# A change to a kernel

A Trainium2 kernel in Tile. Each change is traced through the code before it is run; then its result is given, and at the end why.

## The inputs

From the reference program:

~~~python
D_MODEL = 1024
BATCH = 1
SEQ = 256
DEPTH = 2
HEAD_DIM = D_MODEL // 16
DIL_GROUPS = ((128, 1), (512, 4), (2048, 16))
DIL_HEADS_PER_GROUP = 4
DIL_HEADS = len(DIL_GROUPS) * DIL_HEADS_PER_GROUP
DIL_WIDTH = DIL_HEADS * HEAD_DIM
DIL_OUT = DIL_HEADS_PER_GROUP * HEAD_DIM
DIL_BLOCK = 128
SB_HEADS = 8
SB_WIDTH = SB_HEADS * HEAD_DIM
SB_BLOCK = 128
CONV_CH = D_MODEL // 2
CONV_WIDTH = 31
N_BRANCH = 3
IN_SPLITS = (3 * DIL_WIDTH, 3 * DIL_WIDTH + 3 * SB_WIDTH, 3 * DIL_WIDTH + 3 * SB_WIDTH + 2 * CONV_CH)
IN_COLS = IN_SPLITS[-1] + N_BRANCH * D_MODEL
D_FF = ((8 * D_MODEL // 3 + 127) // 128) * 128
N_EXPERTS = 8
TOP_K = 2
D_FF_EXPERT = D_FF
MOE_BLOCK = 256
N_DENSE = (DEPTH + 1) // 2
N_MOE = DEPTH // 2
EPS = 1e-6
ALIBI_MAX_BIAS = 8.0
kernel_name = 'hybrid_dilated_stickbreak_conformer_moe'
_drawn_inputs = setup_inputs
def setup_inputs(seed: int = 0) -> dict:
    key = jax.random.key(seed)
    ks = jax.random.split(key, 22)
    L = DEPTH
    def nrm(k, shape, scale):
        return jax.random.normal(k, shape, jnp.float32) * scale
    def gain(k, shape):
        return 1.0 + 0.02 * jax.random.normal(k, shape, jnp.float32)
    return {
        'x': nrm(ks[0], (BATCH, SEQ, D_MODEL), 1.0),
        'attn_norm_g': gain(ks[1], (L, D_MODEL)),
        'w_in': nrm(ks[2], (L, D_MODEL, IN_COLS), D_MODEL ** -0.5),
        'q_norm_g': gain(ks[3], (L, HEAD_DIM)),
        'k_norm_g': gain(ks[4], (L, HEAD_DIM)),
        'conv_w': nrm(ks[5], (L, CONV_WIDTH, CONV_CH), CONV_WIDTH ** -0.5),
        'conv_b': nrm(ks[6], (L, CONV_CH), 0.02),
        'conv_norm_g': gain(ks[7], (L, CONV_CH)),
        'conv_norm_b': nrm(ks[8], (L, CONV_CH), 0.02),
        'w_branch_a': nrm(ks[9], (L, DIL_OUT, D_MODEL), DIL_OUT ** -0.5),
        'w_branch_b': nrm(ks[10], (L, SB_WIDTH, D_MODEL), SB_WIDTH ** -0.5),
        'w_branch_c': nrm(ks[11], (L, CONV_CH, D_MODEL), CONV_CH ** -0.5),
        'w_out': nrm(ks[12], (L, D_MODEL, D_MODEL), D_MODEL ** -0.5),
        'ffn_norm_g': gain(ks[13], (L, D_MODEL)),
        'w_ffn_gate': nrm(ks[14], (N_DENSE, D_MODEL, D_FF), D_MODEL ** -0.5),
        'w_ffn_up': nrm(ks[15], (N_DENSE, D_MODEL, D_FF), D_MODEL ** -0.5),
        'w_ffn_down': nrm(ks[16], (N_DENSE, D_FF, D_MODEL), D_FF ** -0.5),
        'w_router': nrm(ks[17], (N_MOE, D_MODEL, N_EXPERTS), D_MODEL ** -0.5),
        'b_router': nrm(ks[18], (N_MOE, N_EXPERTS), 0.01),
        'w_exp_gate': nrm(ks[19], (N_MOE, N_EXPERTS, D_MODEL, D_FF_EXPERT), D_MODEL ** -0.5),
        'w_exp_up': nrm(ks[20], (N_MOE, N_EXPERTS, D_MODEL, D_FF_EXPERT), D_MODEL ** -0.5),
        'w_exp_down': nrm(ks[21], (N_MOE, N_EXPERTS, D_FF_EXPERT, D_MODEL), D_FF_EXPERT ** -0.5),
    }
def setup_inputs(seed=0):
    import zlib
    import numpy as np
    out = dict(_drawn_inputs(seed))
    spreads = {}
    factors = {'q_norm_g': 3.214, 'k_norm_g': 3.967, 'conv_norm_b': 3.302, 'conv_norm_g': 2.882}
    for name, (base, spread) in spreads.items():
        noise = np.random.default_rng([zlib.crc32(name.encode()), seed]).standard_normal(out[name].shape)
        drawn = base * np.exp(spread * noise) if base else spread * noise
        out[name] = jnp.asarray(drawn.astype(out[name].dtype))
    for name, factor in factors.items():
        out[name] = (out[name] * factor).astype(out[name].dtype)
    return out
~~~

## The kernel

This version passes the check below.

~~~python
from contextlib import ExitStack
import concourse.bass as bass
import concourse.tile as tile
from concourse import mybir
from concourse._compat import with_exitstack
F32 = mybir.dt.float32
F32R = mybir.dt.float32r
I32 = mybir.dt.int32
U32 = mybir.dt.uint32
AF = mybir.ActivationFunctionType
ALU = mybir.AluOpType
AX = mybir.AxisListType
P = 128
D = 1024
S = 256
TT = S // P
KT = D // P
L = 2
HD = 64
NG = 3
HPG = 4
NHA = NG * HPG
NHB = 8
CCH = 512
CT = CCH // P
TAPS = 31
DFF = 2816
FT = DFF // P
NE = 8
EPS = 1e-6
RAW_BUFS = 5
PART_BUFS = 4
SLABS = 19
MORE_BUFS = 6
AHEAD = 3
POOL_EVERY = 1000000
MOE_SLABS = 10
CONV_DVE = 2
COL_QK_A = 0
COL_V_A = 1536
COL_Q_B = 2304
COL_K_B = 2816
COL_V_B = 3328
COL_U_VAL = 3840
COL_U_GATE = 4352
COL_GATES = 4864
DIL = (1, 4, 16)
REACH = (128, 512, 2048)
BIG = 1e30
C_ID = 0
C_TRI = C_ID + P
C_ONE = C_TRI + P
C_IOTA = C_ONE + P
C_DIST = C_IOTA + S
C_SBM = C_DIST + NG * S
C_COLS = C_SBM + P
R_AG = 0
R_FG = R_AG + L * KT
R_NG = R_FG + L * KT
R_NB = R_NG + L * CT
R_CB = R_NB + L * CT
R_QG = R_CB + L * CT
R_KG = R_QG + L
R_TAP = R_KG + L
R_WR = R_TAP + L * TAPS * CT
R_BR = R_WR + KT * NE
R_COLS = R_BR + NE
def _constants():
    import numpy as np
    c = np.zeros((P, C_COLS), np.float32)
    c[:, C_ID:C_ID + P] = np.eye(P, dtype=np.float32)
    p = np.arange(P)[:, None]
    k = np.arange(S)[None, :]
    for g in range(NG):
        dist = p + P - k
        ok = (dist >= 0) & (dist % DIL[g] == 0) & (dist <= REACH[g])
        c[:, C_DIST + g * S:C_DIST + (g + 1) * S] = np.where(ok, dist, BIG * 100)
    kk = np.arange(P)[None, :]
    c[:, C_SBM:C_SBM + P] = np.where(kk < p, 0.0, -BIG)
    c[:, C_TRI:C_TRI + P] = (p < kk).astype(np.float32)
    c[:, C_ONE:C_ONE + P] = 1.0
    c[:, C_IOTA:C_IOTA + S] = k
    return c
def _columns(h):
    import numpy as np
    def chan(a):
        return a.reshape(-1, P).T
    parts = [chan(h["attn_norm_g"]), chan(h["ffn_norm_g"]), chan(h["conv_norm_g"]), chan(h["conv_norm_b"]),
             chan(h["conv_b"]), np.concatenate([h["q_norm_g"].T] * 2), np.concatenate([h["k_norm_g"].T] * 2),
             chan(h["conv_w"]),
             h["w_router"][0].reshape(KT, P, NE).transpose(1, 0, 2).reshape(P, KT * NE),
             np.broadcast_to(h["b_router"], (P, NE))]
    return np.ascontiguousarray(np.concatenate(parts, axis=1))
class _Stream:
    UNIT = 1024
    def __init__(self, tc, raw_pool, part_pool, ahead):
        self.tc = tc
        self.nc = tc.nc
        self.raw_pool = raw_pool
        self.part_pool = part_pool
        self.ahead = ahead
        self.plan = []
        self.units = []
        self.raws = {}
        self.more_pool = None
        self.hold = None
        self.pin = 0
        self.turn = -1
        self.made = 0
        self.used = 0
    def raw_tile(self, shape):
        n = RAW_BUFS + (MORE_BUFS if self.more_pool else 0)
        self.turn = (self.turn + 1) % n
        pool = self.raw_pool if self.turn < RAW_BUFS else self.more_pool
        return pool.tile(shape, F32, tag="raw", name="raw")
    def add(self, key, srcs, kn, n):
        ci = len(self.plan)
        self.plan.append((srcs, kn, n))
        ku = self.UNIT // n
        for u in range(kn // ku):
            self.units.append((key, ci, u, ku, n))
    def _make(self):
        nc = self.nc
        key, ci, u, ku, n = self.units[self.made]
        self.made += 1
        srcs, kn, _ = self.plan[ci]
        if ci not in self.raws:
            raw = self.raw_tile([P, kn * n])
            view = raw.rearrange("p (k n) -> p k n", n=n)
            c = 0
            for src in srcs:
                w = src.shape[-1]
                nc.sync.dma_start(view[:, :, c:c + w], src)
                c += w
            self.raws = {ci: raw}
        part = self.raws[ci][:, u * self.UNIT:(u + 1) * self.UNIT]
        hi = self.part_pool.tile([P, self.UNIT], F32R, tag="hi", name="hi")
        lo = self.part_pool.tile([P, self.UNIT], F32R, tag="lo", name="lo")
        ins = [nc.scalar.activation(hi, part, AF.Copy),
               (nc.gpsimd if self.made % POOL_EVERY == 0 else nc.vector).tensor_tensor(
                   lo, part, hi.bitcast(F32), op=ALU.subtract)]
        if self.pin:
            self.pin -= 1
            for i in ins:
                self.tc.keep_in_program_order(i)
        return (key, hi.rearrange("p (k n) -> p k n", n=n), lo.rearrange("p (k n) -> p k n", n=n))
    def start(self):
        self.queue = []
        self._fill()
    def _fill(self):
        while (self.made < len(self.units) and self.made - self.used < self.ahead
               and self.units[self.made][0] != self.hold):
            self.queue.append(self._make())
    def next(self, key):
        if not self.queue:
            self.queue.append(self._make())
        k, hi, lo = self.queue.pop(0)
        assert k == key, (k, key)
        self.used += 1
        self._fill()
        return hi, lo
@with_exitstack
def tile_kernel(ctx, tc, x, w_in, w_branch_a, w_branch_b, w_branch_c, w_out, ffn_norm_g, w_ffn_gate,
                w_ffn_up, w_ffn_down, w_exp_gate, w_exp_up, w_exp_down, columns, consts, out, dbg=None):
    nc = tc.nc
    dbg = dbg or {}
    pe, act, dve, pool = nc.tensor, nc.scalar, nc.vector, nc.gpsimd
    cst = ctx.enter_context(tc.tile_pool(name="cst", bufs=1))
    raw_pool = ctx.enter_context(tc.tile_pool(name="raw", bufs=RAW_BUFS))
    part_pool = ctx.enter_context(tc.tile_pool(name="part", bufs=PART_BUFS))
    hp = ctx.enter_context(tc.tile_pool(name="hp", bufs=1))
    small = ctx.enter_context(tc.tile_pool(name="small", bufs=4))
    dense = ExitStack()
    slab = dense.enter_context(tc.tile_pool(name="slab", bufs=SLABS))
    work = dense.enter_context(tc.tile_pool(name="work", bufs=2))
    ps_mm = ctx.enter_context(tc.tile_pool(name="ps_mm", bufs=4, space=bass.MemoryType.PSUM))
    ps_ax = ctx.enter_context(tc.tile_pool(name="ps_ax", bufs=4, space=bass.MemoryType.PSUM))
    def mm_bank(name):
        return ps_mm.tile([P, 512], F32, tag="mm", name=name)
    def ax_bank(name):
        return ps_ax.tile([P, 512], F32, tag="ax", name=name)
    def T(shape, name, dt=F32):
        return slab.tile(shape, dt, tag="T", name=name)
    def tA(shape, name, dt=F32):
        return work.tile(shape, dt, tag="tA", name=name, bufs=2)
    def tB(shape, name, dt=F32):
        return work.tile(shape, dt, tag="tB", name=name, bufs=4)
    def tC(shape, name, dt=F32):
        return work.tile(shape, dt, tag="tC", name=name, bufs=3)
    def dump(name, ap):
        if name in dbg:
            nc.sync.dma_start(dbg[name], ap)
    con = cst.tile([P, C_DIST], F32, name="con")
    att = work.tile([P, C_COLS - C_DIST], F32, tag="att", name="att", bufs=1)
    cols = cst.tile([P, R_COLS], F32, name="cols")
    xs = [cst.tile([P, D], F32, name=f"x{t}") for t in range(TT)]
    nc.scalar.dma_start(con[:, :P], consts[:, :P])
    for t in range(TT):
        nc.sync.dma_start(xs[t], x[0, t * P:(t + 1) * P, :])
    nc.scalar.dma_start(cols, columns)
    nc.scalar.dma_start(con[:, P:], consts[:, P:C_DIST])
    nc.scalar.dma_start(att, consts[:, C_DIST:])
    ident = con[:, C_ID:C_ID + P]
    ones = con[:, C_ONE:C_ONE + P]
    half = cst.tile([P, 16], F32, name="half")
    pool.memset(half, -0.5)
    zero = cst.tile([P, 1], F32, name="zero")
    pool.memset(zero, 0.0)
    wr = cols[:, R_WR:R_WR + KT * NE].rearrange("p (k e) -> p k e", e=NE)
    brow = cols[:, R_BR:R_BR + NE]
    def col(r):
        return cols[:, r:r + 1]
    ws = _Stream(tc, raw_pool, part_pool, ahead=AHEAD)
    def k_tiles(w, k0, kn, c0, n):
        return w[k0 * P:(k0 + kn) * P, c0:c0 + n].rearrange("(k p) n -> p k n", p=P)
    def plan_proj(key, ws_c0, n):
        kn = 2 * _Stream.UNIT // (n * len(ws_c0))
        for k0 in range(0, KT, kn):
            ws.add(key, [k_tiles(w, k0, kn, c0, n) for w, c0 in ws_c0], kn, n * len(ws_c0))
    def plan_rows(key, w, k):
        for k0 in range(0, k, 2):
            ws.add(key, [k_tiles(w, k0, 2, 0, D)], 2, D)
    def plan_swiglu(key, wg, wu, wd, by_half):
        for c in range(0, DFF - 256, 512):
            plan_proj(key + "_g", [(wg, c)], 512)
            plan_proj(key + "_u", [(wu, c)], 512)
        plan_proj(key + "_gu", [(wg, DFF - 256), (wu, DFF - 256)], 256)
        if by_half:
            for h in range(2):
                for k0 in range(0, FT, 4):
                    kn = min(4, FT - k0)
                    ws.add(key + "_dh", [k_tiles(wd, k0, kn, h * 512, 512)], kn, 512)
        else:
            plan_rows(key + "_d", wd, FT)
    FFC = [(c, min(512, DFF - c)) for c in range(0, DFF, 512)]
    GATE_ORDER = (0, 2, 1)
    for l in range(L):
        for c in range(3):
            plan_proj("qk_a", [(w_in[l], COL_QK_A + 512 * c)], 512)
        plan_proj("v_a", [(w_in[l], COL_V_A)], 512)
        plan_proj("v_a", [(w_in[l], COL_V_A + 512)], 256)
        plan_proj("u_g", [(w_in[l], COL_U_GATE)], 512)
        plan_proj("u_v", [(w_in[l], COL_U_VAL)], 512)
        plan_proj("q_b", [(w_in[l], COL_Q_B)], 512)
        plan_proj("k_b", [(w_in[l], COL_K_B)], 512)
        plan_proj("v_b", [(w_in[l], COL_V_B)], 512)
        for i in GATE_ORDER:
            for c in range(2):
                plan_proj("gate", [(w_in[l], COL_GATES + i * D + c * 512)], 512)
        plan_rows("br", w_branch_a[l], 2)
        plan_rows("br", w_branch_c[l], 4)
        plan_rows("br", w_branch_b[l], 4)
        plan_rows("w_out", w_out[l], 8)
        if l == 0:
            plan_swiglu("f", w_ffn_gate[0], w_ffn_up[0], w_ffn_down[0], False)
    def plan_experts():
        for e in range(NE):
            plan_swiglu("e", w_exp_gate[0, e], w_exp_up[0, e], w_exp_down[0, e], e == NE - 1)
    plan_experts()
    def mm3(dst, ahi, alo, whi, wlo, first, last):
        pe.matmul(dst, ahi, whi, start=first, stop=False)
        pe.matmul(dst, alo, whi, start=False, stop=False)
        pe.matmul(dst, ahi, wlo, start=False, stop=last)
    side = {"pe": [], "conv": [], "rate": 0}
    def later(ticks, fn):
        side["pe"].append([ticks, fn])
    def tick():
        for _ in range(side["rate"]):
            if side["conv"]:
                side["conv"].pop(0)()
        due = [e for e in side["pe"] if e[0] <= 1]
        side["pe"] = [[n - 1, f] for n, f in side["pe"] if n > 1]
        for _, f in due:
            f()
    def flush():
        while side["pe"] or side["conv"]:
            tick()
    def project(key, hhi, hlo, n, banks, w=P, off=0):
        nk = KT
        k = 0
        while k < nk:
            whi, wlo = ws.next(key)
            for j in range(whi.shape[1]):
                for t, b in enumerate(banks):
                    s = slice(off + t * w, off + (t + 1) * w)
                    mm3(b[:, :n], hhi[:, k + j, s], hlo[:, k + j, s], whi[:, j, :], wlo[:, j, :],
                        k + j == 0, k + j == nk - 1)
            k += whi.shape[1]
            tick()
    def row_product(key, nk, lhs, nt, banks, half_major=False):
        k = 0
        while k < nk:
            un = [ws.next(key) for _ in range(2)]
            order = ([(t, h) for h in range(2) for t in range(nt)] if half_major
                     else [(t, h) for t in range(nt) for h in range(2)])
            for t, h in order:
                for j, (whi, wlo) in enumerate(un):
                    ahi, alo = lhs(k + j, t)
                    mm3(banks[t][h], ahi, alo, whi[:, 0, h * 512:(h + 1) * 512],
                        wlo[:, 0, h * 512:(h + 1) * 512], k + j == 0, k + j == nk - 1)
            k += 2
            tick()
    def split_evac(hi, lo, src, scale=None):
        if scale is None:
            act.activation(hi, src, AF.Copy)
            dve.tensor_tensor(lo, src, hi.bitcast(F32), op=ALU.subtract)
        else:
            act.activation(hi, src, AF.Copy, scale=scale)
            dve.scalar_tensor_tensor(lo, src, scale, hi.bitcast(F32), op0=ALU.mult, op1=ALU.subtract)
    def square_sum(rs, t):
        act.activation(T([P, D], "junk"), xs[t], AF.Square, accum_out=rs[:, t:t + 1])
    def rstd_of(rs):
        dve.tensor_scalar(rs, rs, 1.0 / D, EPS, op0=ALU.mult, op1=ALU.add)
        pool.tensor_tensor(rs, rs, half[:, :TT], op=ALU.pow)
    def rms_rstd(name):
        rs = small.tile([P, TT], F32, tag="rstd", name=name, bufs=2)
        for t in range(TT):
            square_sum(rs, t)
        rstd_of(rs)
        return rs
    def gained_transpose(g_row):
        hi = hp.tile([P, KT, S], F32R, tag="hhi", name="hhi")
        lo = hp.tile([P, KT, S], F32R, tag="hlo", name="hlo")
        for kp in range(KT // 2):
            b = ax_bank("xT")
            for j in range(2):
                k = 2 * kp + j
                for t in range(TT):
                    pe.transpose(b[:, j * S + t * P:j * S + (t + 1) * P], xs[t][:, k * P:(k + 1) * P], ident)
            for j in range(2):
                k = 2 * kp + j
                split_evac(hi[:, k, :], lo[:, k, :], b[:, j * S:(j + 1) * S], col(g_row + k))
        return hi, lo
    def head_T(nat, name, scale):
        tl = T([P, 4, S], name)
        for pp in range(2):
            b = ax_bank("hT")
            for j in range(2):
                c = 2 * pp + j
                for t in range(TT):
                    pe.transpose(b[:, j * S + t * P:j * S + (t + 1) * P], nat[:, t, c * P:(c + 1) * P], ident)
            for j in range(2):
                c = 2 * pp + j
                sc = scale(c)
                src = b[:, j * S:(j + 1) * S]
                if sc is None:
                    act.activation(tl[:, c, :], src, AF.Copy)
                else:
                    act.activation(tl[:, c, :], src, AF.Copy, scale=sc)
        return tl
    def natural(banks, rs, n, name):
        tl = T([P, TT, n], name)
        for t in range(TT):
            act.activation(tl[:, t, :], banks[t][:, :n], AF.Copy, scale=rs[:, t:t + 1])
        return tl
    def mixer(l):
        hhi, hlo = gained_transpose(R_AG + l * KT)
        rs = rms_rstd("rs")
        qg = cst.tile([P, 1], F32, name=f"qg{l}")
        dve.tensor_scalar(qg, col(R_QG + l), 1.0 / 8.0, None, op0=ALU.mult)
        kg = col(R_KG + l)
        qkT = [None] * 3
        for c in range(3):
            bk = [mm_bank("qk") for _ in range(TT)]
            project("qk_a", hhi, hlo, 512, bk)
            nat = natural(bk, rs, 512, "qkn")
            sq = T([P, TT, 512], "qksq")
            ss = small.tile([P, TT, 8], F32, tag="qkss", name="qkss")
            for t in range(TT):
                dve.tensor_tensor(sq[:, t, :], nat[:, t, :], nat[:, t, :], op=ALU.mult)
                dve.tensor_reduce(ss[:, t, :], sq[:, t, :].rearrange("p (h c) -> p h c", c=HD),
                                  axis=AX.X, op=ALU.add)
            dve.tensor_scalar(ss, ss, 1.0 / HD, EPS, op0=ALU.mult, op1=ALU.add)
            ssf = ss.rearrange("p t h -> p (t h)")
            pool.tensor_tensor(ssf, ssf, half[:, :TT * 8], op=ALU.pow)
            for t in range(TT):
                v = nat[:, t, :].rearrange("p (h c) -> p h c", c=HD)
                dve.tensor_tensor(v, v, ss[:, t, :].unsqueeze(2).to_broadcast([P, 8, HD]), op=ALU.mult)
            def qk_T(c=c, nat=nat):
                qkT[c] = head_T(nat, "qkT", lambda j: qg if 4 * c + j < NHA // 2 else kg)
            later(5, qk_T)
        va = []
        for n in (512, 256):
            bk = [mm_bank("va") for _ in range(TT)]
            project("v_a", hhi, hlo, n, bk)
            va.append(natural(bk, rs, n, "va"))
        def qk_head(which, h):
            pi = which * (NHA // 2) + h // 2
            return qkT[pi // 4][(h % 2) * HD:(h % 2 + 1) * HD, pi % 4, :]
        def v_head(h, t):
            return va[0][:, t, h * HD:(h + 1) * HD] if h < 8 else va[1][:, t, (h - 8) * HD:(h - 7) * HD]
        def dilated(j0, qt):
            nk = (qt + 1) * P
            per = 2 if qt else 3
            scs = [tA([P, NG, nk], "sc") for _ in range(2)]
            for g0 in range(0, NG, per):
                gs = range(g0, min(NG, g0 + per))
                bs = [ax_bank("sps") for _ in range(2)]
                for g in gs:
                    for e in range(2):
                        h = g * HPG + j0 + e
                        pe.matmul(bs[e][:, (g - g0) * nk:(g - g0 + 1) * nk],
                                  qk_head(0, h)[:, qt * P:(qt + 1) * P], qk_head(1, h)[:, :nk],
                                  start=True, stop=True)
                for e in range(2):
                    for g in gs:
                        h = g * HPG + j0 + e
                        slope = 2.0 ** (-8.0 * (h + 1) / NHA)
                        dist = att[:, (g + 1) * S - nk:(g + 1) * S]
                        dve.scalar_tensor_tensor(scs[e][:, g, :], dist, -slope,
                                                 bs[e][:, (g - g0) * nk:(g - g0 + 1) * nk],
                                                 op0=ALU.mult, op1=ALU.add)
            for e in range(2):
                nm = small.tile([P, 1], F32, tag="nm", name="nm")
                dve.tensor_reduce(nm, scs[e].rearrange("p g k -> p (g k)"), axis=AX.X, op=ALU.max, negate=True)
                den = small.tile([P, 1], F32, tag="den", name="den")
                act.activation(scs[e], scs[e], AF.Exp, bias=nm, accum_out=den)
                dve.reciprocal(den, den)
                dve.tensor_scalar(scs[e], scs[e], den, None, op0=ALU.mult)
            later(2, lambda: dilated_pT(j0, qt, scs))
        pts = {}
        def dilated_pT(j0, qt, scs):
            for e in range(2):
                if qt == 0:
                    pts[e, 0] = T([P, NG, S], "pt0")
                else:
                    pts[e, 1] = tB([P, NG, P], "pt1")
                for kt in range(qt + 1):
                    b = ax_bank("pT")
                    for g in range(NG):
                        pe.transpose(b[:, g * P:(g + 1) * P], scs[e][:, g, kt * P:(kt + 1) * P], ident)
                    dst = pts[e, 1] if kt else pts[e, 0][:, :, qt * P:(qt + 1) * P]
                    act.copy(dst, b[:, :NG * P].rearrange("p (g q) -> p g q", q=P))
            if qt == 1:
                got = dict(pts)
                later(1, lambda: dilated_pv(j0, got))
        oaT = [tC([P, 2, S], "oaThi", F32R), tC([P, 2, S], "oaTlo", F32R)]
        def dilated_pv(j0, pts):
            o = ax_bank("pv")
            for g in range(NG):
                for kt in range(2):
                    for e in range(2):
                        pe.matmul(o[e * HD:(e + 1) * HD, kt * P:S], v_head(g * HPG + j0 + e, kt),
                                  pts[e, kt][:, g, :], start=g == 0 and kt == 0, stop=g == NG - 1 and kt == 1)
            split_evac(oaT[0][:, j0 // 2, :], oaT[1][:, j0 // 2, :], o[:, :S])
        for i in range(4):
            later(2 + 3 * i, lambda i=i: dilated(2 * (i // 2), i % 2))
        bk = [mm_bank("ug") for _ in range(TT)]
        project("u_g", hhi, hlo, 512, bk)
        ug = T([P, TT, 512], "ug")
        for t in range(TT):
            act.activation(ug[:, t, :], bk[t], AF.Sigmoid, scale=rs[:, t:t + 1])
        bk = [mm_bank("uv") for _ in range(TT)]
        project("u_v", hhi, hlo, 512, bk)
        for t in range(TT):
            dve.scalar_tensor_tensor(ug[:, t, :], bk[t], rs[:, t:t + 1], ug[:, t, :],
                                     op0=ALU.mult, op1=ALU.mult)
        uT = T([P, CT, S], "uT")
        acc = T([P, CT, S], "acc")
        def u_transpose():
            for cp in range(CT // 2):
                b = ax_bank("uTp")
                for j in range(2):
                    for t in range(TT):
                        c = 2 * cp + j
                        pe.transpose(b[:, j * S + t * P:j * S + (t + 1) * P], ug[:, t, c * P:(c + 1) * P], ident)
                act.activation(uT[:, 2 * cp:2 * cp + 2, :], b.rearrange("p (c s) -> p c s", s=S), AF.Copy)
        def conv_tap(c, t):
            w = col(R_TAP + (l * TAPS + t) * CT + c)
            lag = TAPS - 1 - t
            if lag == 0:
                dve.tensor_scalar(acc[:, c, :], uT[:, c, :], w, col(R_CB + l * CT + c),
                                  op0=ALU.mult, op1=ALU.add)
            elif c < CONV_DVE:
                dve.scalar_tensor_tensor(acc[:, c, lag:], uT[:, c, :S - lag], w, acc[:, c, lag:],
                                         op0=ALU.mult, op1=ALU.add)
            else:
                tm = work.tile([P, S], F32, tag="tap", name="tap", bufs=4)
                act.activation(tm[:, :S - lag], uT[:, c, :S - lag], AF.Copy, scale=w)
                pool.tensor_tensor(acc[:, c, lag:], acc[:, c, lag:], tm[:, :S - lag], op=ALU.add)
        def conv_start():
            u_transpose()
            for t in range(TAPS - 1, -1, -1):
                for c in range(CT):
                    side["conv"].append(lambda c=c, t=t: conv_tap(c, t))
            side["conv"].append(lambda: later(2, conv_out))
        side["rate"] = 6
        later(1, conv_start)
        qb = [None] * 2
        for which, (key, sc) in enumerate((("q_b", 1.0 / 8.0), ("k_b", None))):
            bk = [mm_bank(key) for _ in range(TT)]
            project(key, hhi, hlo, 512, bk)
            nat = natural(bk, rs, 512, "qbn")
            def qb_T(which=which, nat=nat, sc=sc):
                qb[which] = head_T(nat, "qbT", lambda c: sc)
            later(2, qb_T)
        bk = [mm_bank("vb") for _ in range(TT)]
        project("v_b", hhi, hlo, 512, bk)
        vb = natural(bk, rs, 512, "vb")
        def stick(qt, h0):
            nk = (qt + 1) * P
            nh = 512 // nk
            zs = [ax_bank("z") for _ in range(2)]
            for i in range(nh):
                for e in range(2):
                    ps = slice(e * HD, (e + 1) * HD)
                    c = h0 // 2 + i
                    pe.matmul(zs[e][:, i * nk:(i + 1) * nk], qb[0][ps, c, qt * P:(qt + 1) * P],
                              qb[1][ps, c, :nk], start=True, stop=True)
            sgs = [stick_weights(qt, zs[e]) for e in range(2)]
            later(2, lambda: stick_T(qt, h0, sgs))
        def stick_weights(qt, z):
            nk = (qt + 1) * P
            nh = 512 // nk
            z3 = z.rearrange("p (h k) -> p h k", k=nk)
            zd = z3[:, :, nk - P:]
            mask = att[:, C_SBM - C_DIST:].unsqueeze(1).to_broadcast([P, nh, P])
            dve.tensor_tensor(zd, zd, mask, op=ALU.add)
            kp = tA([P, nh, nk + 1], "kp")
            sg = tB([P, nh, nk], "sg")
            pool.memset(kp[:, :, nk:nk + 1], 1.0)
            act.activation(kp[:, :, :nk], z3, AF.Sigmoid, scale=-1.0)
            act.activation(sg, z3, AF.Sigmoid)
            for i in range(nh):
                dve.tensor_tensor_scan(kp[:, i, :nk][:, ::-1], kp[:, i, :nk][:, ::-1],
                                       zero.to_broadcast([P, nk]), 1.0, op0=ALU.mult, op1=ALU.add)
            dve.tensor_tensor(sg, sg, kp[:, :, 1:], op=ALU.mult)
            return sg
        aTs = {}
        def stick_T(qt, h0, sgs):
            nh = 512 // ((qt + 1) * P)
            for e in range(2):
                if qt == 0:
                    aTs[e, 0] = T([P, nh, S], "aT0")
                else:
                    aTs[e, 1] = tB([P, nh, P], "aT1")
                b = ax_bank("aT")
                for kt in range(qt + 1):
                    for i in range(nh):
                        o = (kt * nh + i) * P
                        pe.transpose(b[:, o:o + P], sgs[e][:, i, kt * P:(kt + 1) * P], ident)
                for kt in range(qt + 1):
                    src = b[:, kt * nh * P:(kt + 1) * nh * P].rearrange("p (h q) -> p h q", q=P)
                    act.copy(aTs[e, 1] if kt else aTs[e, 0][:, h0 // 2:h0 // 2 + nh, qt * P:(qt + 1) * P], src)
            if qt == 1:
                got = dict(aTs)
                later(1, lambda: stick_pv(h0, got))
        obT = [T([P, 4, S], "obThi", F32R), T([P, 4, S], "obTlo", F32R)]
        def stick_pv(h0, aTs):
            o = ax_bank("obp")
            c = h0 // 2
            for i in range(2):
                for kt in range(2):
                    for e in range(2):
                        h = h0 + 2 * i + e
                        pe.matmul(o[e * HD:(e + 1) * HD, i * S + kt * P:(i + 1) * S],
                                  vb[:, kt, h * HD:(h + 1) * HD],
                                  aTs[e, 1][:, i, :] if kt else aTs[e, 0][:, c + i, :],
                                  start=kt == 0, stop=kt == 1)
            split_evac(obT[0][:, c:c + 2, :], obT[1][:, c:c + 2, :], o.rearrange("p (c q) -> p c q", q=S))
        def conv_out():
            cn = T([P, TT, CCH], "cn")
            for t in range(TT):
                b = ax_bank("cT")
                for c in range(CT):
                    pe.transpose(b[:, c * P:(c + 1) * P], acc[:, c, t * P:(t + 1) * P], ident)
                st = small.tile([P, 6], F32, tag="bst", name="bst")
                mv = small.tile([P, 2], F32, tag="bmv", name="bmv")
                dve.bn_stats(st, b)
                dve.bn_aggr(mv, st)
                rc = small.tile([P, 1], F32, tag="brc", name="brc")
                dve.tensor_scalar(rc, mv[:, 1:2], EPS, None, op0=ALU.add)
                pool.tensor_tensor(rc, rc, half[:, :1], op=ALU.pow)
                dve.tensor_scalar(cn[:, t, :], b, mv[:, 0:1], rc, op0=ALU.subtract, op1=ALU.mult)
            oc = T([P, CT, S], "oc")
            for cp in range(CT // 2):
                b = ax_bank("cTb")
                for j in range(2):
                    c = 2 * cp + j
                    for t in range(TT):
                        pe.transpose(b[:, j * S + t * P:j * S + (t + 1) * P], cn[:, t, c * P:(c + 1) * P],
                                     ident)
                for j in range(2):
                    c = 2 * cp + j
                    act.activation(oc[:, c, :], b[:, j * S:(j + 1) * S], AF.Silu,
                                   scale=col(R_NG + l * CT + c), bias=col(R_NB + l * CT + c))
            hi = T([P, CT, S], "ochi", F32R)
            lo = T([P, CT, S], "oclo", F32R)
            split_evac(hi, lo, oc)
            ocT.extend((hi, lo))
        ocT = []
        for i, job in enumerate(((0, 0), (1, 0), (1, 4))):
            later(2 + 3 * i, lambda job=job: stick(*job))
        gates = {}
        for i in GATE_ORDER:
            for c in range(2):
                bk = [mm_bank("gt") for _ in range(TT)]
                project("gate", hhi, hlo, 512, bk)
                sgt = T([P, TT, 512], "sgt")
                for t in range(TT):
                    act.activation(sgt[:, t, :], bk[t], AF.Sigmoid, scale=rs[:, t:t + 1])
                gates[i, c] = sgt
        flush()
        mg = [T([P, D], f"mg{t}") for t in range(TT)]
        for i, (br, nk) in enumerate(((oaT, 2), (ocT, 4), (obT, 4))):
            gi = GATE_ORDER[i]
            bank = ax_bank if i == 1 else mm_bank
            bk = [[bank("br") for _ in range(2)] for _ in range(TT)]
            row_product("br", nk, lambda k, t: (br[0][:, k, t * P:(t + 1) * P], br[1][:, k, t * P:(t + 1) * P]),
                        TT, bk, half_major=True)
            for h in range(2):
                for t in range(TT):
                    m = mg[t][:, h * 512:(h + 1) * 512]
                    g = gates[gi, h][:, t, :]
                    if i == 0:
                        dve.tensor_tensor(m, g, bk[t][h], op=ALU.mult)
                    else:
                        dve.tensor_tensor(g, g, bk[t][h], op=ALU.mult)
                        dve.tensor_tensor(m, m, g, op=ALU.add)
        for t in range(TT):
            dump(f"mg{l}{t}", mg[t])
        mhi = hp.tile([P, KT, S], F32R, tag="hhi", name="mhi")
        mlo = hp.tile([P, KT, S], F32R, tag="hlo", name="mlo")
        for kp in range(KT // 2):
            b = mm_bank("mT")
            for j in range(2):
                k = 2 * kp + j
                for t in range(TT):
                    pe.transpose(b[:, j * S + t * P:j * S + (t + 1) * P], mg[t][:, k * P:(k + 1) * P], ident)
            sl = slice(2 * kp, 2 * kp + 2)
            split_evac(mhi[:, sl, :], mlo[:, sl, :], b.rearrange("p (c s) -> p c s", s=S))
        bk = [[ax_bank("wo") for _ in range(2)] for _ in range(TT)]
        if l == L - 1:
            ws.hold = "e_g"
        row_product("w_out", KT, lambda k, t: (mhi[:, k, t * P:(t + 1) * P], mlo[:, k, t * P:(t + 1) * P]),
                    TT, bk)
        add_residual(bk)
    def add_residual(bk):
        for t in range(TT):
            for h in range(2):
                xh = xs[t][:, h * 512:(h + 1) * 512]
                dve.tensor_tensor(xh, xh, bk[t][h], op=ALU.add)
    def ffn():
        hhi, hlo = gained_transpose(R_FG)
        rs = rms_rstd("rsf")
        aT = {}
        def turn(c0, a):
            nf = a.shape[-1] // P
            hi = T([P, nf, S], "fhi", F32R)
            lo = T([P, nf, S], "flo", F32R)
            for fp in range(nf // 2):
                b = ax_bank("faT")
                for j in range(2):
                    f = 2 * fp + j
                    for t in range(TT):
                        pe.transpose(b[:, j * S + t * P:j * S + (t + 1) * P], a[:, t, f * P:(f + 1) * P], ident)
                sl = slice(2 * fp, 2 * fp + 2)
                split_evac(hi[:, sl, :], lo[:, sl, :], b.rearrange("p (c s) -> p c s", s=S))
            aT[c0 // 512] = (hi, lo)
        for c0, n in FFC:
            bg = [mm_bank("fg") for _ in range(TT)]
            project("f_g" if n == 512 else "f_gu", hhi, hlo, 512, bg)
            a = T([P, TT, n], "fa")
            for t in range(TT):
                act.activation(a[:, t, :], bg[t][:, :n], AF.Silu, scale=rs[:, t:t + 1])
            bu = [mm_bank("fu") for _ in range(TT)] if n == 512 else [b[:, n:] for b in bg]
            if n == 512:
                project("f_u", hhi, hlo, 512, bu)
            for t in range(TT):
                dve.scalar_tensor_tensor(a[:, t, :], bu[t][:, :n], rs[:, t:t + 1], a[:, t, :],
                                         op0=ALU.mult, op1=ALU.mult)
            later(1, lambda c0=c0, a=a: turn(c0, a))
        later(1, lambda: None)
        bk = [[mm_bank("fd") for _ in range(2)] for _ in range(TT)]
        tick()
        row_product("f_d", FT, lambda k, t: (aT[k // 4][0][:, k % 4, t * P:(t + 1) * P],
                                             aT[k // 4][1][:, k % 4, t * P:(t + 1) * P]), TT, bk)
        add_residual(bk)
    def moe_weights():
        grow = T([P, D], "grow")
        nc.gpsimd.dma_start(grow, ffn_norm_g[1].partition_broadcast(P))
        wrg = cst.tile([P, KT, NE], F32, name="wrg")
        dve.tensor_tensor(wrg, wr, cols[:, R_FG + KT:R_FG + 2 * KT].unsqueeze(2).to_broadcast([P, KT, NE]),
                          op=ALU.mult)
        return grow, wrg
    def moe():
        grow, wrg = moe_weights()
        hhi = hp.tile([P, TT, D], F32R, tag="hhi", name="mhhi")
        hlo = hp.tile([P, TT, D], F32R, tag="hlo", name="mhlo")
        rs = small.tile([P, TT], F32, tag="rstd", name="rsm", bufs=2)
        hns, lgs = [], []
        for t in range(TT):
            hn = T([P, D], "hn")
            pool.tensor_tensor(hn, xs[t], grow, op=ALU.mult)
            hns.append(hn)
        xTs = []
        for t in range(TT):
            square_sum(rs, t)
            tl = T([P, KT, P], "xTf")
            for q in range(2):
                b = ax_bank("xTr")
                for j in range(4):
                    k = 4 * q + j
                    pe.transpose(b[:, j * P:(j + 1) * P], xs[t][:, k * P:(k + 1) * P], ident)
                (act.copy if q else dve.tensor_copy)(tl[:, 4 * q:4 * q + 4, :].rearrange("p k s -> p (k s)"), b)
            xTs.append(tl)
        rstd_of(rs)
        for t in range(TT):
            b = ax_bank("lg")
            for k in range(KT):
                pe.matmul(b[:, :NE], xTs[t][:, k, :], wrg[:, k, :], start=k == 0, stop=k == KT - 1)
            lgs.append(b)
        for t in range(TT):
            tc.keep_in_program_order(act.activation(hhi[:, t, :], hns[t], AF.Copy))
        for t in range(TT):
            pool.tensor_tensor(hlo[:, t, :], hns[t], hhi[:, t, :].bitcast(F32), op=ALU.subtract)
        sels, picks = [], []
        for t in range(TT):
            lg = small.tile([P, NE], F32, tag="lg", name="lg")
            dve.scalar_tensor_tensor(lg, lgs[t][:, :NE], rs[:, t:t + 1], brow, op0=ALU.mult, op1=ALU.add)
            top = small.tile([P, 8], F32, tag="top", name="top")
            idx = small.tile([P, 8], U32, tag="idx", name="idx")
            dve.max(top, lg)
            dve.max_index(idx, top, lg)
            fi = small.tile([P, 2], F32, tag="fi", name="fi")
            dve.tensor_copy(fi, idx[:, :2])
            s1 = small.tile([P, NE], F32, tag="s1", name="s1")
            sel = cst.tile([P, NE], F32, name=f"sel{t}")
            io = con[:, C_IOTA:C_IOTA + NE]
            dve.tensor_scalar(s1, io, fi[:, 0:1], None, op0=ALU.is_equal)
            dve.scalar_tensor_tensor(sel, io, fi[:, 1:2], s1, op0=ALU.is_equal, op1=ALU.add)
            sels.append(sel)
            picks.append((top, s1))
        slots = []
        for t in range(TT):
            b = ax_bank("rk")
            pe.matmul(b[:, :NE], con[:, C_TRI:C_TRI + P], sels[t], start=True, stop=t == 0)
            if t == 1:
                pe.matmul(b[:, :NE], ones, sels[0], start=False, stop=True)
            sl = cst.tile([P, NE], F32, name=f"slot{t}")
            dve.tensor_scalar(sl, sels[t], -4096.0, 4096.0, op0=ALU.mult, op1=ALU.add)
            dve.tensor_tensor(sl, sl, b[:, :NE], op=ALU.add)
            slots.append(sl)
        def weigh():
            gs = []
            for t in range(TT):
                top, s1 = picks[t]
                gt = small.tile([P, 2], F32, tag="gt", name="gt")
                ng = small.tile([P, 1], F32, tag="ng", name="ng")
                dve.tensor_scalar(ng, top[:, 0:1], -1.0, None, op0=ALU.mult)
                act.activation(gt[:, 1:2], top[:, 1:2], AF.Exp, bias=ng)
                dve.tensor_scalar(gt[:, 0:1], gt[:, 1:2], 1.0, None, op0=ALU.add)
                dve.reciprocal(gt[:, 0:1], gt[:, 0:1])
                dve.tensor_tensor(gt[:, 1:2], gt[:, 1:2], gt[:, 0:1], op=ALU.mult)
                s2 = small.tile([P, NE], F32, tag="s2", name="s2")
                dve.tensor_tensor(s2, sels[t], s1, op=ALU.subtract)
                g = cst.tile([P, NE], F32, name=f"g{t}")
                dve.tensor_scalar(g, s1, gt[:, 0:1], None, op0=ALU.mult)
                dve.scalar_tensor_tensor(g, s2, gt[:, 1:2], g, op0=ALU.mult, op1=ALU.add)
                gs.append(g)
            return gs
        def gather(e0, s0):
            pm = work.tile([P, TT, 2, P], F32R, tag="pm", name="pm", bufs=2)
            for t in range(TT):
                for i in range(2):
                    dve.tensor_scalar(pm[:, t, i, :], con[:, C_IOTA + s0:C_IOTA + s0 + P],
                                      slots[t][:, e0 + i:e0 + i + 1], None, op0=ALU.is_equal)
            xg = [[T([P, KT, P], f"xg{i}{q}", F32R) for q in range(2)]
                  for i in range(2)]
            for kp in range(KT // 2):
                for q, src in enumerate((hhi, hlo)):
                    b = ax_bank("xgp")
                    for j in range(2):
                        k = 2 * kp + j
                        for t in range(TT):
                            pe.matmul(b[:, j * S:(j + 1) * S], src[:, t, k * P:(k + 1) * P],
                                      pm[:, t, :, :].rearrange("p i s -> p (i s)"),
                                      start=t == 0, stop=t == TT - 1)
                    bv = b.rearrange("p (j i s) -> p j i s", j=2, i=2)
                    for i in range(2):
                        (dve.tensor_copy if i else act.copy)(xg[i][q][:, 2 * kp:2 * kp + 2, :], bv[:, :, i, :])
            pts = []
            for i in range(2):
                b = ax_bank("pmT")
                for t in range(TT):
                    pe.transpose(b[:, t * P:(t + 1) * P], pm[:, t, i, :].bitcast(F32), ident)
                pt = work.tile([P, S], F32R, tag="pmt", name="pmt", bufs=4)
                act.activation(pt, b[:, :S], AF.Copy)
                pts.append(pt)
            rss = []
            for i in range(2):
                b = ax_bank("rss")
                for t in range(TT):
                    pe.matmul(b[:, 0:1], pm[:, t, i, :].bitcast(F32), rs[:, t:t + 1], start=t == 0,
                              stop=t == TT - 1)
                r1 = small.tile([P, 1], F32, tag="rss", name="rss")
                dve.tensor_copy(r1, b[:, 0:1])
                rss.append(r1)
            return xg, pts, rss
        def scatter(e, pt, yhi, ylo, h):
            sl = slice(h * 512, (h + 1) * 512)
            for t in range(TT):
                b = ax_bank("sc")
                pe.matmul(b, pt[:, t * P:(t + 1) * P], yhi[:, sl], start=True, stop=False)
                pe.matmul(b, pt[:, t * P:(t + 1) * P], ylo[:, sl], start=False, stop=True)
                dve.scalar_tensor_tensor(xs[t][:, sl], b, gs[t][:, e:e + 1], xs[t][:, sl],
                                         op0=ALU.mult, op1=ALU.add)
                if e == NE - 1:
                    nc.sync.dma_start(out[0, t * P:(t + 1) * P, sl], xs[t][:, sl])
        def expert(e, xg, pt, r1, beside):
            aT = {}
            def turn(c0, a):
                nf = a.shape[-1] // P
                b = ax_bank("eaT")
                for f in range(nf):
                    pe.transpose(b[:, f * P:(f + 1) * P], a[:, f * P:(f + 1) * P], ident)
                hl = T([P, 2, nf, P], "ehl", F32R)
                split_evac(hl[:, 0], hl[:, 1], b[:, :nf * P].rearrange("p (f s) -> p f s", s=P))
                aT[c0 // 512] = hl
            for c0, n in FFC:
                bg = mm_bank("eg")
                project("e_g" if n == 512 else "e_gu", xg[0], xg[1], 512, [bg])
                a = work.tile([P, n], F32, tag="ea", name="ea", bufs=3)
                act.activation(a, bg[:, :n], AF.Silu, scale=r1)
                bu = bg[:, n:]
                if n == 512:
                    bu = mm_bank("eu")
                    project("e_u", xg[0], xg[1], 512, [bu])
                dve.scalar_tensor_tensor(a, bu[:, :n], r1, a, op0=ALU.mult, op1=ALU.mult)
                later(1, lambda c0=c0, a=a: turn(c0, a))
            nxt = beside()
            tick()
            yhi = T([P, D], "yhi", F32R)
            ylo = T([P, D], "ylo", F32R)
            def y_half(h, bank):
                sl = slice(h * 512, (h + 1) * 512)
                split_evac(yhi[:, sl], ylo[:, sl], bank)
                scatter(e, pt, yhi, ylo, h)
            if e < NE - 1:
                bk = [[mm_bank("ed") for _ in range(2)]]
                row_product("e_d", FT, lambda k, t: (aT[k // 4][:, 0, k % 4, :], aT[k // 4][:, 1, k % 4, :]),
                            1, bk)
                for h in range(2):
                    later(1, lambda h=h: y_half(h, bk[0][h]))
            else:
                for h in range(2):
                    b = mm_bank("ed")
                    for k in range(0, FT, 2):
                        whi, wlo = ws.next("e_dh")
                        for j in range(2):
                            hl = aT[(k + j) // 4]
                            mm3(b, hl[:, 0, (k + j) % 4, :], hl[:, 1, (k + j) % 4, :], whi[:, j, :], wlo[:, j, :],
                                k + j == 0, k + j == FT - 1)
                        tick()
                    later(1, lambda h=h, b=b: y_half(h, b))
                tick()
            return nxt
        gs = []
        def all_experts(s0, got):
            for e in range(NE):
                xg, pts, rss = got
                more = e % 2 and e + 1 < NE
                nxt = expert(e, xg[e % 2], pts[e % 2], rss[e % 2], lambda: gather(e + 1, s0) if more else None)
                got = nxt or got
        first = gather(0, 0)
        ws.hold = None
        ws.pin = PART_BUFS
        gs.extend(weigh())
        b = ax_bank("cnt")
        for t in range(TT):
            pe.matmul(b[:, :NE], ones, sels[t], start=t == 0, stop=t == TT - 1)
        top = small.tile([P, 1], F32, tag="cnt", name="cnt", bufs=1)
        dve.tensor_reduce(top, b[:, :NE], axis=AX.X, op=ALU.max)
        cnt = small.tile([P, 1], I32, tag="cnti", name="cnti", bufs=1)
        dve.tensor_copy(cnt, top)
        all_experts(0, first)
        most = nc.values_load(cnt[0:1, 0:1], min_val=0, max_val=S)
        with tc.If(most > P):
            plan_experts()
            all_experts(P, gather(0, P))
    ws.start()
    for l in range(L):
        mixer(l)
        for t in range(TT):
            dump(f"xm{l}{t}", xs[t])
        if l == 0:
            ffn()
            for t in range(TT):
                dump(f"xf{t}", xs[t])
        else:
            dense.close()
            slab = ctx.enter_context(tc.tile_pool(name="slab2", bufs=MOE_SLABS))
            work = ctx.enter_context(tc.tile_pool(name="work2", bufs=2))
            ws.more_pool = ctx.enter_context(tc.tile_pool(name="more", bufs=MORE_BUFS))
            moe()
_INS = ["x", "w_in", "w_branch_a", "w_branch_b", "w_branch_c", "w_out", "ffn_norm_g", "w_ffn_gate",
        "w_ffn_up", "w_ffn_down", "w_exp_gate", "w_exp_up", "w_exp_down"]
_OUTS = [((1, S, D), "float32")]
def _arrays(inputs):
    import numpy as np
    full = {name: np.asarray(a) for name, a in inputs.items()}
    host = {name: np.ascontiguousarray(full[name]) for name in _INS}
    host["columns"] = _columns(full)
    host["consts"] = _constants()
    return host
def kernel(**inputs):
    import numpy as np
    import concourse.bacc as bacc
    from concourse.bass_utils import run_bass_kernel_spmd
    nc = bacc.Bacc("TRN2", target_bir_lowering=False, num_devices=1)
    arrays, args = {}, []
    host = _arrays(inputs)
    for name, a in host.items():
        arrays[f"in_{name}_dram"] = a
        args.append(nc.dram_tensor(f"in_{name}_dram", a.shape, mybir.dt.from_np(a.dtype),
                                   kind="ExternalInput").ap())
    for i, (shape, dt) in enumerate(_OUTS):
        args.append(nc.dram_tensor(f"out_{i}_dram", shape, mybir.dt.from_np(np.dtype(dt)),
                                   kind="ExternalOutput").ap())
    with tile.TileContext(nc) as tc:
        tile_kernel(tc, *args)
    r = run_bass_kernel_spmd(nc, [arrays], core_ids=[0])
    return r.results[0]["out_0_dram"]
~~~

## The check

Each version is built for the chip and then run in the instruction-level simulator with its race detector on. The run must end, and the outputs must be finite and agree with the reference within bounds. A version can fail by a data race, a semaphore race, a deadlock, NaN or inf, wrong values, a read of memory that it has not written, or a refusal by the build. The simulator fills memory that was never written with NaN and refuses most reads of bytes that still belong to an earlier tile. Tile gives a tile its slot at its first write; tiles of one tag take their slots in the order in which the code first writes them, while other ready work may be reordered; a deadlock over slots is found when the kernel is built.

## Change 1, to the kernel above

~~~diff
--- before.py
+++ after.py
@@ -33,6 +33,7 @@
 SLABS = 19
 MORE_BUFS = 6
 AHEAD = 3
+WARM = 7
 POOL_EVERY = 1000000
 MOE_SLABS = 10
 CONV_DVE = 2
@@ -197,15 +198,18 @@
     nc.scalar.dma_start(con[:, :P], consts[:, :P])
     for t in range(TT):
         nc.sync.dma_start(xs[t], x[0, t * P:(t + 1) * P, :])
-    nc.scalar.dma_start(cols, columns)
-    nc.scalar.dma_start(con[:, P:], consts[:, P:C_DIST])
-    nc.scalar.dma_start(att, consts[:, C_DIST:])
+    nc.scalar.dma_start(cols[:, :R_TAP], columns[:, :R_TAP])
     ident = con[:, C_ID:C_ID + P]
     ones = con[:, C_ONE:C_ONE + P]
     half = cst.tile([P, 16], F32, name="half")
     pool.memset(half, -0.5)
     zero = cst.tile([P, 1], F32, name="zero")
     pool.memset(zero, 0.0)
+    warm = work.tile([P, 512], F32R, tag="tB", name="warm", bufs=4)
+    dve.memset(warm.bitcast(F32), 0.0)
+    wb = ax_bank("warm")
+    for i in range(WARM):
+        pe.matmul(wb, warm[:, :P], warm, start=True, stop=True)
     wr = cols[:, R_WR:R_WR + KT * NE].rearrange("p (k e) -> p k e", e=NE)
     brow = cols[:, R_BR:R_BR + NE]
     def col(r):
@@ -214,7 +218,7 @@
     def k_tiles(w, k0, kn, c0, n):
         return w[k0 * P:(k0 + kn) * P, c0:c0 + n].rearrange("(k p) n -> p k n", p=P)
     def plan_proj(key, ws_c0, n):
-        kn = 2 * _Stream.UNIT // (n * len(ws_c0))
+        kn = (2 if ws.plan else 1) * _Stream.UNIT // (n * len(ws_c0))
         for k0 in range(0, KT, kn):
             ws.add(key, [k_tiles(w, k0, kn, c0, n) for w, c0 in ws_c0], kn, n * len(ws_c0))
     def plan_rows(key, w, k):
@@ -417,7 +421,7 @@
                 act.activation(scs[e], scs[e], AF.Exp, bias=nm, accum_out=den)
                 dve.reciprocal(den, den)
                 dve.tensor_scalar(scs[e], scs[e], den, None, op0=ALU.mult)
-            later(2, lambda: dilated_pT(j0, qt, scs))
+            later(3, lambda: dilated_pT(j0, qt, scs))
         pts = {}
         def dilated_pT(j0, qt, scs):
             for e in range(2):
@@ -444,7 +448,7 @@
                                   pts[e, kt][:, g, :], start=g == 0 and kt == 0, stop=g == NG - 1 and kt == 1)
             split_evac(oaT[0][:, j0 // 2, :], oaT[1][:, j0 // 2, :], o[:, :S])
         for i in range(4):
-            later(2 + 3 * i, lambda i=i: dilated(2 * (i // 2), i % 2))
+            later(2 + 4 * i, lambda i=i: dilated(2 * (i // 2), i % 2))
         bk = [mm_bank("ug") for _ in range(TT)]
         project("u_g", hhi, hlo, 512, bk)
         ug = T([P, TT, 512], "ug")
@@ -484,7 +488,7 @@
                 for c in range(CT):
                     side["conv"].append(lambda c=c, t=t: conv_tap(c, t))
             side["conv"].append(lambda: later(2, conv_out))
-        side["rate"] = 6
+        side["rate"] = 5
         later(1, conv_start)
         qb = [None] * 2
         for which, (key, sc) in enumerate((("q_b", 1.0 / 8.0), ("k_b", None))):
@@ -508,7 +512,7 @@
                     pe.matmul(zs[e][:, i * nk:(i + 1) * nk], qb[0][ps, c, qt * P:(qt + 1) * P],
                               qb[1][ps, c, :nk], start=True, stop=True)
             sgs = [stick_weights(qt, zs[e]) for e in range(2)]
-            later(2, lambda: stick_T(qt, h0, sgs))
+            later(3, lambda: stick_T(qt, h0, sgs))
         def stick_weights(qt, z):
             nk = (qt + 1) * P
             nh = 512 // nk
@@ -590,7 +594,7 @@
             ocT.extend((hi, lo))
         ocT = []
         for i, job in enumerate(((0, 0), (1, 0), (1, 4))):
-            later(2 + 3 * i, lambda job=job: stick(*job))
+            later(2 + 4 * i, lambda job=job: stick(*job))
         gates = {}
         for i in GATE_ORDER:
             for c in range(2):
@@ -879,6 +883,9 @@
             plan_experts()
             all_experts(P, gather(0, P))
     ws.start()
+    nc.sync.dma_start(cols[:, R_TAP:], columns[:, R_TAP:])
+    nc.sync.dma_start(con[:, P:], consts[:, P:C_DIST])
+    nc.sync.dma_start(att, consts[:, C_DIST:])
     for l in range(L):
         mixer(l)
         for t in range(TT):
~~~

### Trace

1. Hunks in order.
- `WARM = 7`: a count.
- Start-up DMAs: the scalar queue now loads `con[:, :P]` and `cols[:, :R_TAP]` only. New are `warm` (tag `tB`, [128, 512] F32R), a memset on it, `wb` (one `ax` bank) and seven matmuls.
- `plan_proj`: `kn` is halved while `ws.plan` is empty.
- `dilated_pT` delay 2→3; `dilated` spacing 3→4 ticks.
- `side["rate"]` 6→5.
- `stick_T` delay 2→3; `stick` spacing 3→4.
- After `ws.start()`: `cols[:, R_TAP:]`, `con[:, P:]` and `att` are loaded on sync.

2. Moved loads. Is any byte read before its writer is traced? Before `ws.start()` only views are formed (`wr`, `brow`, `ident`, `ones`). `ws.start()` runs `_make` three times; it touches `raw`, `hi` and `lo` only. The first readers are in `mixer`: `gained_transpose` reads `ident` (columns 0..127, still loaded early) and `col(g_row + k)` at R_AG, below R_TAP. `R_QG`, `R_KG`, `R_CB`, `R_NG`, `R_NB` and R_FG are all below R_TAP too. Taps, `wr` and `brow` are at or above R_TAP; `att` is read first in `dilated`. The two column ranges meet at R_TAP with no gap, as do `con[:, :P]` and `con[:, P:]`. Each writer precedes its reader in program order, so Tile draws the dependency.

3. Could the sync queue stall on raw slots ahead of those loads? Three units are made with `kn` = 2, `ku` = 2, one unit per chunk: three raw tiles in five slots. None waits, and the constants follow.

4. `kn` change. For the first call `ws.plan` is empty, so `kn` = 1*1024/512 = 2. It is fixed before the loop, giving k0 = 0, 2, 4, 6: four chunks of [128, 1024]. Each `add` gives `kn // ku` = 1 unit. `_make` with u = 0 slices columns 0:1024, exactly the raw tile. `project` still meets four units of width 2, so ticks and k order are unchanged. A 1024-column raw tile already occurs in the `_dh` plan (`kn` = 2 at the tail), sharing the larger slot.

5. Two more raws shift `self.turn` by 2 mod 5. When `more_pool` appears, `turn` moves through 0..10 from another phase. Indices below 5 take `raw_pool`, the others `more_pool`; each pool hands out any freed slot, and raws are freed in the order their parts are made. No reader waits for a later raw.

6. `warm`. Slot size: 512 fp32 equals `sg` ([P, nh, nk] with nh*nk = 512), so the tag does not grow. All 512 columns are memset before the matmuls read them. Shapes: stationary [128, 128], moving [128, 512], output [128, 512] fp32, which is one bank, the limit the Trainium skill states for a matmul output. All seven use `start=True` on one engine; the skill has matmuls complete in program order. Nothing reads `wb`; its slot and the `tB` slot are released after the last matmul.

7. Is the memset legal? VectorE writes SBUF through `warm.bitcast(F32)`, then PE reads the bytes as F32R. Every other F32R matmul operand here is written through an F32R-typed output, while bitcasts are used for reading. A builder rule that the producer of such an operand must have rounded it would matter. The Trainium skill does not say there is one, and no printed line shows it. Zero is exact in any rounding. This stays an open risk.

8. Tick schedule, counted from the registration of `dilated` (T0), four ticks per 512-wide projection: u_g 1–4, u_v 5–8, q_b 9–12, k_b 13–16, v_b 17–20, gates 21–44. `qkT[2]` fires five ticks after its projection, inside the 256-wide `v_a`, before T0 ends. `dilated` now runs at 2, 6, 10, 14; `dilated_pT` at 5, 9, 13, 17; `dilated_pv` at 10 and 18.

9. Does `tA` (two slots) deadlock? Each `dilated` takes both for `scs`; the last readers are transposes at 5, 9, 13 and 17, always before the next allocation at 6, 10 and 14, and before `kp` at 22. `kp` is finished within its own `stick` call. With delay 3 and spacing 4 the reader precedes the next writer.

10. Sticks: registered after tick 20, so 22, 26, 30; `stick_T` 25, 29, 33; `stick_pv` 30 and 34. Are operands ready? `qb_T` fires at 14 and 18, and `vb` exists after 20. `tB` at 29: two `sg` and two `aT1`, four in all. At 30 `stick` runs before `stick_pv` (its entry is older): the `sg` pair of job 1 was last read at 29, so two slots are free for the new pair while `aT1` holds two. At 33 the earlier `aT1` pair has been read at 30. `pt1` at 9 and 17 is read at 10 and 18.

11. Dictionary reuse: at 13 `pts[e, 0]` is rebound, yet `got = dict(pts)` was captured at 9, so `dilated_pv` at 10 uses the first pair. `aTs[e, 0]` is meant to serve both stick jobs.

12. Conv at rate 5. `conv_start` fires at 9; the queue holds 31*4 + 1 = 125 items, popped at ticks 10..34. The last calls `later(2, conv_out)` before that tick forms its due list, so `conv_out` runs at 35, within the gates and before `flush()`. `ocT` is filled before the branch products, and the tap order per channel is unchanged.

13. `T` slots (19). Around tick 14: qkT 3, va 2, pt0 2, uT, acc, qbn and qbT, 11. At 32: uT, acc, qbT 2, vb, aT0 2, obT 2, sgt 3, 12. At 35: acc, obT 2, sgt 3, cn, oc, ochi, oclo, 10. At the merge: sgt 6, obT 2, oc pair, mg 2, 12. The longer lifetimes fit.

14. `ax` banks are taken and evacuated within each job, so new pairings in one tick hold none across jobs. Numerics are unchanged: the same products in the same k order.

15. Weighing. The riskiest new access is the F32R read of `warm` after an F32-typed memset; `dve.memset(warm.bitcast(F32), 0.0)` covers all its bytes and closes the unwritten-memory question, leaving only a possible producer check in the build. Slot order, ticks and moved loads all close. The forecast is a pass, with a build refusal as the likeliest alternative.

Verdict before the run: it passes the check (chance of passing: 77 in 100).

### Result

The version passed the check.

## Why change 1 passed

A near version deadlocked:

~~~text
DeadlockException: Deadlock detected!
Tile sc_711 (needed by I-719, InstTensorScalarPtr from kernel.py::410) is waiting for a slot of tag 'tA' of pool 'work' (bufs=2); all of that tag's slots are held by sc_628, sc_629.
Tile pT_742 (needed by I-743, InstMatmult from kernel.py::431) is waiting for a slot of tag 'ax' of pool 'ps_ax' (bufs=4); all of that tag's slots are held by sps_713, sps_714, sps_723, sps_724.
Tile vb_1224 (needed by I-1230, InstMatmult from kernel.py::261) is waiting for a slot of tag 'mm' of pool 'ps_mm' (bufs=4); all of that tag's slots are held by k_b_1039, k_b_1040, q_b_859, q_b_860.
[cut]
~~~

From that version to this one (the hunks that bear on the fault; 7 others are left out):

~~~diff
--- before.py
+++ after.py
@@ -445,5 +449,5 @@
             split_evac(oaT[0][:, j0 // 2, :], oaT[1][:, j0 // 2, :], o[:, :S])
         for i in range(4):
-            later(2 + 3 * i, lambda i=i: dilated(2 * (i // 2), i % 2))
+            later(2 + 4 * i, lambda i=i: dilated(2 * (i // 2), i % 2))
         bk = [mm_bank("ug") for _ in range(TT)]
         project("u_g", hhi, hlo, 512, bk)
~~~

The change could most easily have broken at the two `tA` slots. `dilated` fills both with `scs`, and only the transposes in `dilated_pT`, now queued by `later(3, ...)`, release them. The line that keeps this right is `later(2 + 4 * i, lambda i=i: dilated(...))`. Dilated jobs run at ticks 2, 6, 10, 14 and their transposes at 5, 9, 13, 17, so each reader is traced before the next writer.

The near version already had the delay of 3 (the printed hunk does not alter it, and the message numbers `pT_742` after `sc_711`, which a delay of 2 would not give) but kept `2 + 3 * i`. Its second job and the first job's `dilated_pT` both fell on tick 5. The job had been queued earlier, so it ran first. The message agrees: `sc_711` waits for `tA`, held by `sc_628` and `sc_629`. `pT_742` waits for `ax`, held by `sps_713`, `sps_714`, `sps_723`, `sps_724`. Those are the job's four score banks: with `qt` 1, `per` is 2, so two rounds of two. They cannot be evacuated without `sc_711`, which closes the cycle. The waiting `vb_1224` is likely downstream.

The rule comes from the check's statement and the message: tiles of one tag get slots in code order, so the last reader of a slot must be able to run before the next first write. The build found the deadlock, so that version gave no program.

On a chip. No chip run of this version is shown, and a pass in the simulator leaves that open.

The trace in hindsight. The forecast was right. Step 9 decided it: its ticks (readers at 5, 9, 13, 17; writers at 6, 10, 14) recount correctly, and its sentence "With delay 3 and spacing 4 the reader precedes the next writer" names the condition that the near version breaks. The later numbers also recount: 125 conv items at five a tick fill ticks 10 to 34, and `conv_out` runs at 35. One count in step 13 is too high: at tick 32 the two `qbT` tiles are already free, since `stick` last reads them at tick 30, so 10 slots are held and not 12. The conclusion that the tiles fit is unaffected. The result settles the doubt left open in step 7: the build accepts `warm` written through `warm.bitcast(F32)` and read as F32R. It also bears out steps 5 and 13, the raw turn and the `T` slots, for this build. The trace did not say that the old spacing of 3 with the new delay of 3 would collide.

To carry over. When a deferred reader is delayed further, list the ticks of each slot's reader and of the next first write of the same tag. If both land on one tick, the order of the queue decides, and a writer queued earlier than the reader can deadlock the build.
